# A change to a kernel

A Trainium2 kernel in Tile. Each change is traced through the code before it is run; then its result is given, and at the end why.

## The inputs

From the reference program:

~~~python
D_MODEL = 1024
BATCH = 1
SEQ = 256
DEPTH = 2
GRID_W = 64
CTX_LEN = 256
MIX_WIDTH = D_MODEL
FNET_WIDTH = MIX_WIDTH // 2
FNET_GROUPS = 4
FNET_GROUP_DIM = FNET_WIDTH // FNET_GROUPS
GLA_WIDTH = MIX_WIDTH - FNET_WIDTH
GLA_HEADS = 4
GLA_DV = GLA_WIDTH // GLA_HEADS
GLA_DK = GLA_DV // 2
GLA_QK = GLA_HEADS * GLA_DK
GATE_RANK = 16
GATE_NORMALIZER = 16.0
GLA_CHUNK = 64
D_FF = 2816
N_EXPERTS = 8
TOP_K = 2
EXPERT_FF = 3584
N_DENSE = (DEPTH + 1) // 2
N_MOE = DEPTH // 2
EPS = 1e-6
SPLIT_POINTS = (FNET_WIDTH,
                FNET_WIDTH + GLA_QK,
                FNET_WIDTH + 2 * GLA_QK,
                FNET_WIDTH + 2 * GLA_QK + GLA_WIDTH,
                FNET_WIDTH + 2 * GLA_QK + 2 * GLA_WIDTH,
                FNET_WIDTH + 2 * GLA_QK + 2 * GLA_WIDTH + GATE_RANK)
IN_WIDTH = FNET_WIDTH + 2 * GLA_QK + 2 * GLA_WIDTH + 2 * GATE_RANK
kernel_name = 'hybrid_fnet_gla_moe_dit'
_drawn_inputs = setup_inputs
def setup_inputs(seed: int = 0) -> dict:
    key = jax.random.key(seed)
    ks = jax.random.split(key, 26)
    nrm = lambda k, shape, s: jax.random.normal(k, shape, jnp.float32) * s
    D = D_MODEL
    return {
        'x': nrm(ks[0], (BATCH, SEQ, D), 1.0),
        'c': nrm(ks[1], (BATCH, D), 1.0),
        'ctx': nrm(ks[2], (BATCH, CTX_LEN, D), 1.0),
        'c_ctx': nrm(ks[3], (D,), 1.0),
        'w_mod': nrm(ks[4], (DEPTH, D, 6 * D), 0.5 * D ** -0.5),
        'b_mod': nrm(ks[5], (DEPTH, 6 * D), 0.02),
        'norm_mix_w': 1.0 + nrm(ks[6], (DEPTH, D), 0.02),
        'norm_ffn_w': 1.0 + nrm(ks[7], (DEPTH, D), 0.02),
        'w_in': nrm(ks[8], (DEPTH, D, IN_WIDTH), D ** -0.5),
        'w_gate_f': nrm(ks[9], (DEPTH, GATE_RANK, GLA_QK), GATE_RANK ** -0.5),
        'b_gate_f': nrm(ks[10], (DEPTH, GLA_QK), 0.5),
        'w_gate_b': nrm(ks[11], (DEPTH, GATE_RANK, GLA_QK), GATE_RANK ** -0.5),
        'b_gate_b': nrm(ks[12], (DEPTH, GLA_QK), 0.5),
        'gla_norm_w': 1.0 + nrm(ks[13], (DEPTH, GLA_DV), 0.02),
        'w_out': nrm(ks[14], (DEPTH, MIX_WIDTH, D), MIX_WIDTH ** -0.5),
        'ffn_w1': nrm(ks[15], (N_DENSE, D, D_FF), D ** -0.5),
        'ffn_w3': nrm(ks[16], (N_DENSE, D, D_FF), D ** -0.5),
        'ffn_w2': nrm(ks[17], (N_DENSE, D_FF, D), D_FF ** -0.5),
        'router_w': nrm(ks[18], (N_MOE, D, N_EXPERTS), D ** -0.5),
        'moe_w1': nrm(ks[19], (N_MOE, N_EXPERTS, D, EXPERT_FF), D ** -0.5),
        'moe_w3': nrm(ks[20], (N_MOE, N_EXPERTS, D, EXPERT_FF), D ** -0.5),
        'moe_w2': nrm(ks[21], (N_MOE, N_EXPERTS, EXPERT_FF, D), EXPERT_FF ** -0.5),
        'final_norm_w': 1.0 + nrm(ks[22], (D,), 0.02),
    }
def setup_inputs(seed=0):
    import zlib
    import numpy as np
    out = dict(_drawn_inputs(seed))
    spreads = {}
    factors = {'norm_mix_w': 4.62, 'norm_ffn_w': 3.311, 'gla_norm_w': 8.0, 'final_norm_w': 2.83}
    for name, (base, spread) in spreads.items():
        noise = np.random.default_rng([zlib.crc32(name.encode()), seed]).standard_normal(out[name].shape)
        drawn = base * np.exp(spread * noise) if base else spread * noise
        out[name] = __import__('jax').numpy.asarray(drawn.astype(out[name].dtype))
    for name, factor in factors.items():
        out[name] = (out[name] * factor).astype(out[name].dtype)
    return out
~~~

## The kernel

This version passes the check below. Parts that the changes do not touch are left out, as marked.

~~~python
import math
from contextlib import ExitStack
import numpy as np
import concourse.bass as bass
import concourse.tile as tile
from concourse import mybir
from concourse._compat import with_exitstack
F32 = mybir.dt.float32
F32R = mybir.dt.float32r
BF = mybir.dt.bfloat16
I32 = mybir.dt.int32
U32 = mybir.dt.uint32
AF = mybir.ActivationFunctionType
OP = mybir.AluOpType
PSUM = bass.MemoryType.PSUM
D = 1024
L = 256
KB = 8
DFF = 2816
NFB = DFF // 128
NE = 8
EFF = 3584
EPS = 1e-6
LEVELS = [1, 2, 4, 8, 16, 32, 64]
NRM, NHM, NLM, AHI, ALO = 11, 3, 2, 2, 1
LATER = 250
MA = 2
NHB = 4
TURNS = (128, 64, 128, 64, 128, 64, 128, 64)
# ... lines 30 to 35 stand in the diff
    ident = np.eye(128)
    tri1 = i[:, None] <= i[None, :]
    sq = np.stack([ident, np.ones((128, 128)), tri1], 1)
    masks = []
    for h in LEVELS:
        m = ((i[:, None] // (2 * h)) == (i[None, :] // (2 * h))) & ((i[:, None] // h) != (i[None, :] // h))
        masks.append(m)
    masks = np.stack(masks, 1).astype(np.int32)
    l = np.arange(L)
    ang = 2 * np.pi * ((l[:, None] * l[None, :]) % L) / L
    dl = np.concatenate([np.cos(ang), np.sin(ang)], 1).reshape(2, 128, 512).transpose(1, 0, 2)
    ang = 2 * np.pi * ((i[:, None] * i[None, :]) % 128) / 128
    s = 1.0 / math.sqrt(L * 128)
    dd = np.stack([np.cos(ang) * s, -np.sin(ang) * s], 1)
    f = np.float32
    i8 = np.arange(8)
    rt = np.concatenate([(i8[None, :] < i8[:, None]).reshape(-1), np.arange(1, 129), RANKS, TURNS, i8, 1024 * (i8 == 0)])
    return {
        "k_rt": np.ascontiguousarray(rt[None, :], f),
        "k_sq": np.ascontiguousarray(sq, f),
        "k_masks": np.ascontiguousarray(masks),
        "k_dl": np.ascontiguousarray(dl, f),
        "k_dd": np.ascontiguousarray(dd, f),
    }
@with_exitstack
def hybrid_kernel(ctx: ExitStack, tc: tile.TileContext, a: dict, out: bass.AP, dbg=None, upto="end"):
    nc = tc.nc
    dbg = dbg or {}
    def dump(name, src):
        if name in dbg:
            nc.sync.dma_start(dbg[name], src)
    consts = ctx.enter_context(tc.tile_pool(name="consts", bufs=1))
    modp = ctx.enter_context(tc.tile_pool(name="mods", bufs=1))
    ringp = ctx.enter_context(tc.tile_pool(name="rings", bufs=1, reuse_waits="tile"))
    turn = {"mraw": 0, "blk": 0}
    def ring(kind, i, dt):
        return ringp.tile([128, 4, 512], dt, name=f"{kind}{i}", tag=f"{kind}{i}")
    spots = [ring("rr", i, F32) for i in range(4)]
    def spot(i, n=1):
        return spots[i // 4][:, i % 4:i % 4 + n, :].rearrange("p a b -> p (a b)")
    def blk(dt=F32R):
        k = turn["blk"]
        turn["blk"] += 1
        if k % 2 == 0:
            turn["pair"] = ring("rb", k // 2 % 4, dt)
        assert turn["pair"].dtype == dt
        return turn["pair"][:, k % 2 * 2:k % 2 * 2 + 2]
    wp = ExitStack()
    cA = wp.enter_context(tc.tile_pool(name="constsA", bufs=1, reuse_waits="tile"))
# ... lines 85 to 87 left out
    def place_of(x, n, keep=False):
        if x in places:
            make, again = places[x].pop(0)
            if again and not keep:
                places[x].append((make, again - 1))
# ... lines 93 to 111 left out
    def split_unit(u, place=None):
        raw, shape = u
        with tc.high_priority():
            hi, lo = place or (place_of("hi", raw.shape[1]), place_of("lo", raw.shape[1]))
            ins = nc.scalar.activation(hi, raw, AF.Copy).ins
            behind(ins, W.pop("after", None))
            if place is None:
                W["last"] = ins
            nc.vector.tensor_tensor(lo, raw, hi.bitcast(F32), op=OP.subtract)
        return [x.rearrange("p (a b) -> p a b", a=shape[0]) for x in (hi, lo)]
    def wsrc(w2d, r0, nb, c0, cols):
        return w2d[r0:r0 + nb * 128, c0:c0 + cols].rearrange("(k p) c -> p k c", p=128)
    def mm3(ps, lh, ll, rh, rl, start, stop):
        nc.tensor.matmul(ps, lh, rh, start=start, stop=False)
        nc.tensor.matmul(ps, lh, rl, start=False, stop=False)
        nc.tensor.matmul(ps, ll, rh, start=False, stop=stop)
    tables = {"now": None, "load": None, "users": []}
    def behind(ins, other):
        if other is not None:
            tc.add_manual_dep(ins, other.name, mybir.DependencyInfo(mybir.DependencyClass.NoSync,
                                                                    mybir.DependencyReason.DATA))
    class InOrder:
        def __init__(self, engine):
            self.engine, self.last = engine, None
        def __getattr__(self, name):
            def call(*args, **kw):
                r = getattr(self.engine, name)(*args, **kw)
                behind(r.ins, self.last)
                self.last = r.ins
                return r
            return call
    dv, av = InOrder(nc.vector), InOrder(nc.scalar)
    def table_for(func):
        want = "silu_and_others" if func == AF.Silu else "natural_log_exp_and_others"
        if tables["load"] is None or tables["now"] != want:
# ... lines 147 to 150 left out
    def table_act(dst, src, func, **kw):
# ... lines 152 to 154 left out
        tables["users"].append(ins)
    def table_av(dst, src, func):
        table_for(func)
        ins = av.activation(dst, src, func).ins
        behind(ins, tables["load"])
        tables["users"].append(ins)
    cols = consts.tile([128, 56], F32, name="cols")
    nc.scalar.dma_start(cols, a["k_cols"])
# ... lines 163 to 168 left out
    ident, ones, tri1 = (sqc[:, j, :] for j in range(3))
# ... lines 170 to 178 left out
    pcol = cols[:, 16:50]
# ... lines 180 to 185 left out
        return ps0.tile([128, 512], F32, name="sc", tag="sc", bufs=4)
# ... lines 187 to 192 left out
    for s in range(2):
        xs = mx0.tile([128, 2, D], F32, name="xs", tag=("ul", "gs")[s])
        for t in range(2):
            xin.append(xs[:, t, :])
    def rstd_of(ss, pool, first=None):
        y = pool.tile([128, 1], F32, name="rsy", tag="rsy", bufs=4)
        v = pool.tile([128, 1], F32, name="rsv", tag="rsv", bufs=4)
        bias = epsc if first is None else first
# ... lines 201 to 207 left out
    def rstd_newton(ss, first, pool, i):
        v, w, y, t = (pool.tile([128, 1], F32, name=f"rn{j}", tag=f"rn{j}{i}") for j in range(4))
        nc.vector.scalar_tensor_tensor(v, ss, 1.0 / D, first, op0=OP.mult, op1=OP.add)
# ... lines 211 to 220 left out
    def norm_tile(xt, pool, bufs=2, junk=None):
        ss = cA.tile([128, 1], F32, name="ss", tag="ss", bufs=4)
        xn = xt if junk is not None else pool.tile([128, D], F32, name="xn", tag="xn", bufs=bufs)
        nc.scalar.activation(xn if junk is None else junk, xt, AF.Square, accum_out=ss)
# ... lines 225 to 227 left out
    def h_steps(xns, blks, acol, bcol, pool, tr, h32tag, off=0, mix=(0, 1)):
        for k2 in range(4):
            ps = tr([128, 512]).rearrange("p (j t) -> p j t", j=2)
            for j in range(2):
                kb = 2 * k2 + j
                for t in range(2):
                    nc.tensor.transpose(ps[:, j, t * 128:(t + 1) * 128],
                                        xns[t][:, kb * 128:(kb + 1) * 128], ident)
            for j in range(2):
# ... lines 237 to 245 left out
                else:
                    nc.scalar.activation(h32, ps[:, j, :], AF.Identity, scale=ak, bias=bk)
                    nc.scalar.activation(hi, h32, AF.Copy)
                W["dve"] = nc.vector.tensor_tensor(lo, h32, hi.bitcast(F32), op=OP.subtract).ins
            yield
    with tc.high_priority():
        table_act(cs, cols[:, 0:16], AF.Silu)
        nc.vector.tensor_copy(cst[:, :, 0:2], cs.rearrange("p (x k) -> p k x", x=2))
    nc.vector.tensor_copy(sel, ident.rearrange("p (c q) -> p c q", c=4)[:, :, 0:2])
# ... lines 255 to 264 left out
    for kb in range(KB):
# ... lines 266 to 276 left out
        if 0 < kb < 7:
            nc.tensor.matmul(idle, ident, raw[:, 0:512], start=True, stop=True)
    with tc.high_priority():
        nc.scalar.activation(rows[:, 0:256], mps[:, 0:256], AF.Copy)
# ... lines 281 to 301 left out
    def x_steps():
# ... lines 303 to 308 left out
        yield from h_first[1]
# ... lines 310 to 321 left out
    def mod_chunk(l, col, n_src, rows_out=None, cols_out=None):
        accs = []
        for x in range(n_src):
# ... lines 325 to 327 left out
            accs.append(acc)
# ... lines 329 to 338 left out
        for x in range(n_src):
            ps = small([128, 512])
            if rows_out is not None:
                nc.tensor.matmul(ps, ones, accs[x], start=True, stop=True)
                nc.scalar.activation(rows_out[x], ps, AF.Copy)
# ... lines 344 to 349 left out
    def g_mod(l, which, n_src):
        col = (2 if which == 1 else 5) * D
        if (l, which) == (1, 2):
            for hh in range(2):
                yield from mod_chunk(l, col + hh * 512, n_src, cols_out=[gcol[:, hh * 4:(hh + 1) * 4]])
# ... lines 355 to 357 left out
        for hh in range(2):
            yield from mod_chunk(l, col + hh * 512, n_src,
                                 rows_out=[g[:, hh * 512:(hh + 1) * 512] for g in gp[l, which]])
    def s_mod(l, which, n_src):
        mc = modp.tile([128, 2, 16], F32, name="modc", tag="modc", bufs=2)
        modc[l, which] = mc
        for ch in range(4):
            yield from mod_chunk(l, (0 if which == 0 else 3) * D + ch * 512, n_src,
                                 cols_out=[mc[:, x, ch * 4:(ch + 1) * 4] for x in range(n_src)])
    def pull(gen, n):
        for _ in range(n):
            if next(gen, StopIteration) is StopIteration:
# ... lines 370 to 373 left out
    def gate_weights(l, his, los):
        turn["mraw"] = 2
        raw = load_unit(wsrc(a["w_in"][l], 0, 8, L0, 32), (8, 32), ring="mraw")[0].rearrange("p (k d c) -> p k d c", k=8, d=2)
        for i in range(2):
# ... lines 378 to 380 left out
            flat = gin[i].rearrange("p k g c -> p (k g c)")
            with tc.high_priority():
                nc.scalar.activation(his[i], flat, AF.Copy)
                nc.vector.tensor_tensor(los[i], flat, his[i].bitcast(F32), op=OP.subtract)
        return [[x.rearrange("p (k c) -> p k c", k=4) for x in part] for part in (his, los)]
    def mixer(l, hb, mx, mxe, psp, cat, wl, h_next, mods):
        first = l == 0
        seqs = (0, 1) if first else (1,)
        coff = 0 if first else 256
# ... lines 390 to 393 left out
        def block(name, n, dt, tag=None):
            if first or n > 2:
# ... lines 396 to 405 left out
        def feat(c0, ncol, s0, sink):
            n = 512 - s0 * 256
            nb = ncol // 128
            ps = [psp.tile([128, 512], F32, name="mm", tag="mm", bufs=4) for _ in range(nb)]
            for qd in range(2):
                hi, lo = split_unit(load_unit(wsrc(w, qd * 512, 4, c0, ncol), (4, ncol)))
                for c in range(nb):
# ... lines 413 to 419 left out
        def gates_keys(seqs=(0, 1)):
# ... lines 421 to 423 left out
            if first:
                pull(h_next, 1)
            for s in range(2):
# ... lines 427 to 435 left out
                nc.scalar.activation(lfl[:, ts], ps[0][:, ts], AF.Identity, bias=cols[:, 50:51])
                for c in range(2):
                    for i in (0, nch[s] - 1):
                        nc.scalar.activation(ch[s][:, i, c * 256:(c + 1) * 256], ps[1 + c][:, ts], AF.Copy)
        def tok(c0, tiles, sink):
# ... lines 441 to 443 left out
            for qd in range(4):
                hi, lo = split_unit(load_unit(wsrc(w, qd * 256, 2, c0, 512), (2, 512)))
# ... lines 446 to 456 left out
            return psp.tile([128, 512], F32, name="sc", tag="sc", bufs=4)
# ... lines 458 to 474 left out
        def pick(s, rows, i, o, n, h, step):
            base = ch[s][rows, i, o:o + 1]
            return bass.AP(tensor=base.tensor, offset=base.offset,
                           ap=[list(base.ap[0]), [2 * h, n // (2 * h)], [step * 512 + h, 2], [1, h]])
# ... lines 479 to 485 left out
        def gla():
# ... lines 487 to 507 left out
            for s in seqs:
# ... lines 509 to 513 left out
                for r in range(2):
                    nc.scalar.activation(A[s][r], P[r], AF.Copy, scale=2.0)
            yield
            for lv, h in enumerate(LEVELS):
                for s in range(2):
                    if s in seqs:
                        km = kms.pop() if kms else mx.tile([128, 512], F32, name="km", tag="km", bufs=2)
                        nc.scalar.activation(km, pick(s, slice(0, 128), 0, 0, 512, h, 3), AF.Copy)
# ... lines 522 to 528 left out
            def between(s):
# ... lines 530 to 532 left out
                for r in range(2):
                    nc.scalar.activation(X[s][r], P[r], AF.Copy)
            if first:
# ... lines 536 to 539 left out
            for dr in range(2):
                tp = bank()
                for c in range(2):
                    for t in range(2):
                        o = (c * 2 + t) * 128
                        nc.tensor.transpose(tp[:, o:o + 128], ch[0][:, dr * (nch[0] - 1), c * 256 + t * 128:c * 256 + (t + 1) * 128],
                                            ident)
                nc.scalar.activation(kt[dr].rearrange("p c t x -> p (c t x)"), tp, AF.Copy)
# ... lines 548 to 563 left out
            for s in seqs:
# ... lines 565 to 589 left out
                for r in range(2):
                    sqs.append(temp())
                    nc.scalar.activation(sqs[r], os_[r], AF.Square)
                yield
                for r in range(2):
                    rs = temp()
                    rss.append(rs)
# ... lines 597 to 602 left out
                for r in range(2):
# ... lines 604 to 608 left out
                    for j in range(2):
# ... lines 610 to 613 left out
                        nc.scalar.activation(hi, yj, AF.Copy)
                        nc.vector.tensor_tensor(lo, yj, hi.bitcast(F32), op=OP.subtract)
                yield
        def fourier():
            pend = None
            def along_group(s, g, vh, vl):
# ... lines 620 to 626 left out
                nc.scalar.activation(hi, p2, AF.Copy)
                nc.vector.tensor_tensor(lo, p2, hi.bitcast(F32), op=OP.subtract)
            for s in seqs:
                for g in range(4):
# ... lines 631 to 637 left out
                    nc.scalar.activation(vh, ps, AF.Copy)
# ... lines 639 to 645 left out
        s0 = 0 if first else 1
        def sink_q(c, ps):
            for s in seqs:
                nc.scalar.activation(q[s][:, c, :], ps[:, (s - sb) * 256:(s - sb + 1) * 256], AF.Copy, scale=0.125)
        def sink_v(t, ps):
            nc.scalar.activation(v[t // 2][:, t % 2, :], ps, AF.Copy)
        def sink_u(t, ps):
            t -= 2 * sb
            nc.scalar.activation(uh[:, t, :], ps, AF.Copy)
            nc.vector.tensor_tensor(ul[:, t, :], ps, uh[:, t, :].bitcast(F32), op=OP.subtract)
        def sink_g(c0):
            def f(c, ps):
                nc.scalar.activation(gs[:, :, c0 + c, :], ps.rearrange("p (s t) -> p s t", t=256), AF.Copy)
            return f
        G = gla()
        tl = (0, 1, 2, 3) if first else (2, 3)
        for i, _ in enumerate(gates_keys()):
            if i > (-1 if first else 1):
# ... lines 664 to 667 left out
        qgate.append(1)
# ... lines 669 to 671 left out
        vgate.append(1)
        for c0 in range(2):
            for _ in feat(G0 + c0 * 256, 256, s0, sink_g(2 * c0)):
                pull(G, 1)
                pull(mods, 1)
        gate.append(1)
# ... lines 678 to 690 left out
    def w_out(l, cat, seqs, psp, resid, gx, tmp, coff, half, step=None, last=None):
# ... lines 692 to 699 left out
        def add(ps, s, t, hh):
# ... lines 701 to 704 left out
            half(t, hh)
        for s in seqs:
            tiles = (2 * s, 2 * s + 1)
            for hh in range(2):
                pss = {t: psp.tile([128, 512], F32, name="mm", tag="mm", bufs=4) for t in tiles}
                if hh and last:
                    us = []
                    for qd in range(4):
                        us.append(unit(hh, qd, last["place"]() if qd == 3 else None))
                        if step:
                            step()
                        products(pss[tiles[0]], us[qd], tiles[0], qd)
                    add(pss[tiles[0]], s, tiles[0], hh)
                    for qd in range(4):
                        products(pss[tiles[1]], us[qd], tiles[1], qd)
                        if qd in last:
                            last[qd]()
                    add(pss[tiles[1]], s, tiles[1], hh)
                    continue
                for qd in range(4):
                    if step:
                        step()
                    u = unit(hh, qd)
                    if last:
                        last["split"](qd)
# ... lines 730 to 741 left out
    def constants():
# ... lines 743 to 746 left out
        behind(nc.scalar.activation(dl_h, dlr, AF.Copy).ins, W["act"])
        nc.vector.tensor_tensor(dl_l, dlr, dl_h.bitcast(F32), op=OP.subtract)
        nc.scalar.activation(dd_h, ddr, AF.Copy)
        nc.vector.tensor_tensor(dd_l, ddr, dd_h.bitcast(F32), op=OP.subtract)
    def mods0():
        yield from constants()
        yield from g_mod(0, 1, 2)
        yield from s_mod(0, 1, 2)
# ... lines 755 to 768 left out
        some = [hbp.tile([128, 2, 512], F32R, name="hbk") for _ in range(4)]
# ... lines 770 to 774 left out
    ff = tc.alloc_tile_pool(name="ff", bufs=1, side="right", reuse_waits="tile")
# ... lines 776 to 780 left out
    class Norms:
        def __init__(self, l, which, mc, pool, junk, tr=None, blks=None, off=(0, 256)):
            self.cols = lambda s: acols(l, which, mc, 1 - s)
            self.pool, self.junk, self.tr, self.blks, self.off = pool, junk, tr, blks, off
            self.ss, self.ys, self.gens = {}, {}, []
        def half(self, t, hh):
# ... lines 787 to 797 left out
        def start(self, s, pool=None, xns=None, **h32tag):
# ... lines 799 to 801 left out
            self.gens.append(h_steps(xns, self.blks, *self.cols(s), pool or self.pool, lambda sh: self.tr(sh),
                                     h32tag or {"tag": "h32", "bufs": 3}, off=self.off[s], mix=(0, 0, 1)))
        def step(self):
# ... lines 805 to 813 left out
    w_out(0, cat0, (0, 1), ps0, resid, gp[0, 1],
          lambda: ff.tile([128, 512], F32, name="tm", tag="tm", bufs=2), 0, n2.half, n2.step)
# ... lines 816 to 829 left out
    def mods1():
        yield from g_mod(0, 2, 2)
        yield from s_mod(1, 0, 2)
        yield from g_mod(1, 1, 1)
        yield from s_mod(1, 1, 1)
        yield from g_mod(1, 2, 1)
# ... lines 836 to 838 left out
    before = rt[:, 0:64].rearrange("p (e f) -> p e f", e=8)
    iota = rt[:, 64:192]
    ranks, rooms, names, ahead0 = (rt[:, 192 + 8 * i:200 + 8 * i] for i in range(4))
    rw = hbp.tile([128, KB, NE], F32, name="rw", bufs=1)
    nc.gpsimd.dma_start(rw, a["router_w"][0].rearrange("(k p) e -> p k e", p=128))
    rwa = hbp.tile([128, KB, NE], F32, name="rwa", bufs=1)
    lgb = hbp.tile([128, NE], F32, name="lgb", bufs=1)
    lg = hbp.tile([128, 2, NE], F32, name="lg", bufs=1)
# ... lines 847 to 858 left out
    def gated(p1, p3):
        sil = ff.tile([128, 512], F32, name="sil", tag="sil", bufs=2)
        table_act(sil, p1, AF.Silu)
        nc.vector.tensor_mul(sil, sil, p3)
        hb_ = blk()
        nc.scalar.activation(hb_[:, 0, :], sil, AF.Copy)
        nc.vector.tensor_tensor(hb_[:, 1, :], sil, hb_[:, 0, :].bitcast(F32), op=OP.subtract)
        return hb_
    groups = [(0, 8), (8, 8), (16, 6)]
    for gi, (f0, nf) in enumerate(groups):
        hT = []
        first = []
        if gi == 0:
            first = [(up_weights(f, n), up_bank()) for f, n in ((0, "ffn_w1"), (0, "ffn_w3"), (1, "ffn_w1"))]
            for w, p in first:
                up(p, w, CTX)
            while n2.step():
                pass
        for f in range(f0, f0 + nf):
            pp = []
            for n in ("ffn_w1", "ffn_w3"):
                if first:
                    w, p = first.pop(0)
# ... lines 882 to 885 left out
                pp.append(p)
            hT.append(gated(*pp))
            pull(m1, 2)
        last = gi == 2
        if last:
# ... lines 891 to 897 left out
            nc.vector.tensor_mul(rwa, rw, AXM[0][:, :, None].to_broadcast([128, KB, NE]))
            nc.vector.tensor_mul(rw, rw, AXM[1][:, :, None].to_broadcast([128, KB, NE]))
            nc.vector.tensor_reduce(lgb, rw.rearrange("p k e -> p e k"), axis=mybir.AxisListType.X, op=OP.add)
            lgbp = small(None)[:, :NE]
            nc.tensor.matmul(lgbp, ones, lgb, start=True, stop=True)
            nc.vector.tensor_copy(lgb, lgbp)
        for tiles in (((0, 1), (2, 3)) if last else ((0, 1, 2, 3),)):
            for hh in range(2):
                cc = slice(hh * 512, (hh + 1) * 512)
                pss = {t: psF.tile([128, 512], F32, name="y", tag="y", bufs=4) for t in tiles}
                for j0 in range(0, nf, 2):
                    if n1:
                        n1.step()
                    hi, lo = split_unit(load_unit(wsrc(a["ffn_w2"][0], (f0 + j0) * 128, 2, hh * 512, 512), (2, 512)))
                    for t in tiles:
                        ts = slice(t * 128, (t + 1) * 128)
                        for j in range(2):
                            mm3(pss[t], hT[j0 + j][:, 0, ts], hT[j0 + j][:, 1, ts], hi[:, j, :], lo[:, j, :],
                                j0 + j == 0, j0 + j == nf - 1)
                        if j0 + 2 == nf:
# ... lines 918 to 920 left out
                            if last:
                                n1.half(t, hh)
# ... lines 923 to 928 left out
    assert not n1.step()
# ... lines 930 to 939 left out
    ps1 = tc.alloc_tile_pool(name="ps1", bufs=1, space=PSUM, reuse_waits="tile")
    def small(shape):
        return ps1.tile([128, 512], F32, name="sc", tag="sc", bufs=4)
    cats1 = {}
    def cat1(kb):
        if kb not in cats1:
            pair = hbp.tile([128, 2, 2, 256], F32R, name="hbk")
            k0 = kb - kb % 2
            cats1.update({k0: pair[:, 0], k0 + 1: pair[:, 1]})
# ... lines 949 to 957 left out
    def logits(t, hh):
        if hh == 0:
            lgp[t] = small(None)[:, :NE]
        ps = small(None)
        for j in range(4):
            c0 = hh * 512 + j * 128
            nc.tensor.transpose(ps[:, j * 128:(j + 1) * 128], resid[t][:, c0:c0 + 128], ident)
        xT = mx1e()
        nc.scalar.activation(xT, ps, AF.Copy)
# ... lines 967 to 998 left out
    def gather_first(t):
        if t == 0:
            g0.extend(ps1.tile([128, 512], F32, name="g0", tag="mm", bufs=4) for _ in range(2))
# ... lines 1002 to 1005 left out
    def router_half(t, hh):
        nM.half(t, hh)
        routing.append(logits(t, hh))
# ... lines 1009 to 1016 left out
    def moe_up(wn, i, c0, cols, k0, nk):
        return load_unit(wsrc(expert(wn, i), k0 * 128, nk, c0, cols), (nk, cols))
# ... lines 1019 to 1023 left out
    held = dict(places)
    places.clear()
    def split_ahead(qd):
        i, part = qd // 2, slice(qd % 2 * 1024, (qd % 2 + 1) * 1024)
        W["after"] = W["last"]
# ... lines 1029 to 1068 left out
    mo = tc.alloc_tile_pool(name="moe", bufs=1, side="right", reuse_waits="tile")
    mb = tc.alloc_tile_pool(name="moeb", bufs=1, side="right", reuse_waits="tile")
# ... lines 1071 to 1075 left out
    HG = {0: tokens(0)}
# ... lines 1077 to 1087 left out
    hgh, hgl = HG[0]
    h32 = [mb.tile([128, 4, 128], F32, name="h32", tag="ys", bufs=2) for _ in range(2)]
    for turn_ in range(2):
        for eng in range(2):
            for j in range(4):
# ... lines 1093 to 1097 left out
                else:
                    W["after"] = av.activation(hgh[:, kb, :], pj, AF.Identity, scale=ak, bias=bk).ins
# ... lines 1100 to 1102 left out
    dv.tensor_mul(comb, comb, selm)
    dv.tensor_reduce(den, comb, axis=mybir.AxisListType.X, op=OP.add)
    dv.reciprocal(den, den)
    dv.tensor_mul(comb, comb, den[:, :, None].to_broadcast([128, 2, 8]))
    ps1.release()
    psM = ctx.enter_context(tc.tile_pool(name="psM", bufs=1, space=PSUM, reuse_waits="tile"))
    cntp = psM.tile([128, 512], F32, name="cntp", tag="sc", bufs=6 - NHB)[:, :16].rearrange("p (t e) -> p t e", t=2)
    ybank = psM.tile([128, 512], F32, name="y", tag="y", bufs=2)
    whole = modp.tile([128, 10], I32, name="whole")
    def scps():
        return psM.tile([128, 512], F32, name="sc", tag="sc", bufs=6 - NHB)
    acc = []
    turns = modp.tile([128, 6, 8], F32, name="turns")
    def plan():
        nc.tensor.matmul(cntp, ones, selm, start=True, stop=True)
        yield
        sc = [mo.tile([128, 6, 8, 8], F32, name="plan", tag="sil", bufs=2) for _ in range(2)]
        by, c1, c2 = sc[0], sc[1][:, 0], sc[1][:, 1]
        key, rk = sc[1][:, 2, 0], sc[1][:, 2, 1]
        src = sc[1][:, 3].rearrange("p a b -> p (a b)")[:, 0:48].rearrange("p (r e) -> p r e", r=6)
        dv.tensor_copy(src[:, 5], cntp[:, 0, :])
        dv.tensor_add(src[:, 5], src[:, 5], cntp[:, 1, :])
        dv.tensor_copy(src[:, 0:2], pm)
        dv.tensor_copy(src[:, 2:4], comb)
        dv.tensor_copy(src[:, 4], names)
        dv.tensor_add(key, src[:, 5], ahead0)
        yield
        ke, kf = key[:, :, None].to_broadcast([128, 8, 8]), key[:, None, :].to_broadcast([128, 8, 8])
        dv.tensor_tensor(c1, kf, ke, op=OP.is_gt)
        dv.tensor_tensor(c2, kf, ke, op=OP.is_equal)
        dv.tensor_mul(c2, c2, before)
        dv.tensor_add(c1, c1, c2)
        dv.tensor_reduce(rk, c1, axis=mybir.AxisListType.X, op=OP.add)
        yield
        dv.tensor_tensor(c1, rk[:, None, :].to_broadcast([128, 8, 8]), ranks[:, :, None].to_broadcast([128, 8, 8]),
                         op=OP.is_equal)
        for r in range(6):
            dv.tensor_mul(by[:, r], c1, src[:, r, None, :].to_broadcast([128, 8, 8]))
        dv.tensor_reduce(turns, by, axis=mybir.AxisListType.X, op=OP.add)
        yield
        dv.tensor_copy(whole[:, 0:8], turns[:, 4])
        dv.tensor_tensor(key, turns[:, 5], rooms, op=OP.subtract)
        dv.tensor_reduce(rk[:, 0:1], key, axis=mybir.AxisListType.X, op=OP.max)
        dv.tensor_reduce(rk[:, 1:2], src[:, 5], axis=mybir.AxisListType.X, op=OP.max)
        dv.tensor_scalar(rk[:, 0:1], rk[:, 0:1], 0.0, None, op0=OP.max)
        dv.tensor_copy(whole[:, 8:10], rk[:, 0:2])
    gates = []
    fws = []
    def expert_pass(base, rooms_of, number, PM, CB):
# ... lines 1152 to 1157 stand in the diff
            for t in range(2):
                dv.tensor_scalar(oh[:, t], iota, PM(t, e), nM.ys[2 + t], op0=OP.is_equal, op1=OP.mult)
            yield
            HG[e] = tokens(e)
            for k4 in range(2):
                ps = scps()
                for j in range(4):
                    kb = 4 * k4 + j
                    for t in range(2):
                        nc.tensor.matmul(ps[:, j * 128:(j + 1) * 128], resid[2 + t][:, kb * 128:(kb + 1) * 128],
                                         oh[:, t, :], start=(t == 0), stop=(t == 1))
                yield
                h32 = mb.tile([128, 4, 128], F32, name="h32", tag="ys", bufs=2)
                hgh, hgl = (x[:, 4 * k4:4 * k4 + 4, :] for x in HG[e])
                for j in range(4):
                    kb = 4 * k4 + j
                    av.activation(h32[:, j, :], ps[:, j * 128:(j + 1) * 128], AF.Identity,
                                  scale=AXM[0][:, kb:kb + 1], bias=AXM[1][:, kb:kb + 1])
                av.activation(hgh, h32, AF.Copy)
                yield
                dv.tensor_tensor(hgl, h32, hgh.bitcast(F32), op=OP.subtract)
        def gather_group(es):
            es = sorted(es, key=lambda e: rooms_of[e])
            starts, n = {}, 0
            for e in es:
                starts[e] = n
                n += rooms_of[e]
            i = es[0] // 4
            oh = (rxp, mo)[i].tile([128, 2, n], F32R, name="ohg", tag=f"ohg{i}")
            for e in es:
                cols_ = slice(starts[e], starts[e] + rooms_of[e])
                OH[e] = oh[:, :, cols_].bitcast(F32)
                for t in range(2):
                    dv.tensor_scalar(oh[:, t, cols_], iota[:, 0:rooms_of[e]], PM(t, e), None, op0=OP.is_equal)
            yield
            ns = sum(short(e) for e in es)
            hs = mb.tile([128, KB, ns, 64], F32, name="hgs", tag=f"hgs{i}")
            longs = [e for e in es if not short(e)]
            for k, e in enumerate(es[:ns]):
                HG[e] = hs[:, :, k, :]
            for e in longs:
                hg = mb.tile([128, 2, KB, 128], F32R, name="hg", tag=f"hg{e // 2 % 2}")
                HG[e] = hg[:, 0], hg[:, 1]
            for k2 in range(4):
                fc = slice(k2 * 256, (k2 + 1) * 256)
                xh, xl = (mb.tile([128, 2, 256], F32R, name=x, tag="ys", bufs=2) for x in ("xh", "xl"))
                for t in range(2):
                    av.activation(xh[:, t], resid[2 + t][:, fc], AF.Copy, scale=nM.ys[2 + t])
                    dv.scalar_tensor_tensor(xl[:, t], resid[2 + t][:, fc], nM.ys[2 + t], xh[:, t].bitcast(F32),
                                            op0=OP.mult, op1=OP.subtract)
                yield
                for j in range(2):
                    kb = 2 * k2 + j
                    jc = slice(j * 128, (j + 1) * 128)
                    ps = scps()
                    for x in (xh, xl):
                        for t in range(2):
                            nc.tensor.matmul(ps[:, :n], x[:, t, jc], oh[:, t, :], start=(x is xh and t == 0),
                                             stop=(x is xl and t == 1))
                    yield
                    ak, bk = AXM[0][:, kb:kb + 1], AXM[1][:, kb:kb + 1]
                    av.activation(hs[:, kb].rearrange("p a b -> p (a b)"), ps[:, :ns * 64], AF.Identity, scale=ak, bias=bk)
                    h32 = mo.tile([128, 2, 128], F32, name="h32", tag="oht")
                    for k, e in enumerate(longs):
                        pe_ = ps[:, starts[e]:starts[e] + 128]
                        av.activation(HG[e][0][:, kb, :], pe_, AF.Identity, scale=ak, bias=bk)
                        dv.tensor_scalar(h32[:, k], pe_, ak, bk, op0=OP.mult, op1=OP.add)
                        dv.tensor_tensor(HG[e][1][:, kb, :], h32[:, k], HG[e][0][:, kb, :].bitcast(F32), op=OP.subtract)
        def add_rows(e, hh, t, ps):
            if not acc:
                acc.append(mb.tile([128, 2, D], F32, name="macc", tag="macc"))
            to = acc[0][:, t, hh * 512:(hh + 1) * 512]
            if e == 0 and base == 0:
# ... lines 1231 to 1233 left out
            if e == NE - 1:
                squared(t, hh)
        def finish(e, y):
            oh = OH[e]
            gated = base > 0 or e == NE - 1
            ps = scps()
            for t in range(2):
                tc_ = slice(t * 128, (t + 1) * 128)
                if short(e):
                    for o in (0, 64):
                        nc.tensor.matmul(ps[o:o + 64, tc_], oh[:, t, :], ident, start=True, stop=True)
                else:
                    nc.tensor.transpose(ps[:, tc_], oh[:, t, :], ident)
            def high(hh):
                yh, yl = (mb.tile([128, 512], F32R, name=n, tag="ys", bufs=2) for n in ("yh", "yl"))
                av.activation(yh, y[hh], AF.Copy)
                return yh, yl
            if not gated and not short(e):
                yh, yl = high(0)
                yield
            oht = mo.tile([128, 256], F32 if gated or short(e) else F32R, name="oht", tag="oht")
            dv.tensor_scalar(oht, ps[:, 0:256], 0.0, None, op0=OP.is_gt)
            o = [oht[:, t * 128:(t + 1) * 128] for t in range(2)]
            if short(e):
                ys = mb.tile([128, 512], F32, name="yg", tag="ys", bufs=2)
                for hh in range(2):
# ... lines 1260 to 1262 left out
                    elif hh == 0:
                        av.activation(ys, y[0], AF.Copy)
                yield
                for t in range(2):
                    ps = [scps() for _ in range(2)]
# ... lines 1268 to 1275 left out
            if gated:
                yield
                for hh in range(2):
                    yh = mb.tile([128, 512], F32, name="yg", tag="ys", bufs=2)
                    dv.tensor_mul(yh, y[hh], gates[0][:, hh * 512:(hh + 1) * 512])
                    yield
                    ps = [scps() for _ in range(2)]
                    for t in range(2):
                        nc.tensor.matmul(ps[t], o[t], yh, start=True, stop=True)
                    for t in range(2):
                        add_rows(e, hh, t, ps[t])
                    yield
                return
            for hh in range(2):
                dv.tensor_tensor(yl, y[hh], yh.bitcast(F32), op=OP.subtract)
                if hh == 0:
                    yield
                else:
                    for t in range(2):
                        yield
                        add_rows(e, 0, t, ps[t])
                    yield
                ps = [scps() for _ in range(2)]
                for t in range(2):
                    nc.tensor.matmul(ps[t], o[t], yh, start=True, stop=False)
                    nc.tensor.matmul(ps[t], o[t], yl, start=False, stop=True)
                if hh == 0:
                    yh, yl = high(1)
                yield
            for t in range(2):
                add_rows(e, 1, t, ps[t])
                yield
        def gate_rows():
            if gates:
                return
            gates.append(place_of("raw", D, keep=True))
            for hh in range(2):
                dg = mb.tile([128, 4, 128], F32, name="dg", tag="ys", bufs=2)
                for j in range(4):
                    k = 4 * hh + j
                    dv.tensor_scalar(dg[:, j, :], ident, gcol[:, k:k + 1], None, op0=OP.mult)
                yield
                ps = scps()
                nc.tensor.matmul(ps, ones, dg.rearrange("p a b -> p (a b)"), start=True, stop=True)
                yield
                av.activation(gates[0][:, hh * 512:(hh + 1) * 512], ps, AF.Copy)
                yield
        def residual():
            for t in range(2):
                for cc in (slice(0, 512), slice(512, 1024)):
                    dv.tensor_mul(acc[0][:, t, cc], acc[0][:, t, cc], gates[0][:, cc])
                    yield
                    dv.tensor_add(acc[0][:, t, cc], acc[0][:, t, cc], resid[2 + t][:, cc])
                    yield
# ... lines 1330 to 1366 stand in the diff
            for b in range(cols // 512):
                ps = scps()
                for f in range(4):
                    i = 4 * b + f
                    o = i // step * (cols // 2) + i % step
                    nc.tensor.transpose(ps[:, f * 128:(f + 1) * 128], flat[:, o:o + 127 * step + 1:step], ident)
                yield
                ps4 = ps.rearrange("p (f s) -> p f s", f=4)
                hi, lo = (ht[:, x, 4 * b:4 * b + 4] for x in range(2))
                av.activation(hi, ps4, AF.Copy)
# ... lines 1377 to 1393 stand in the diff
                    bc = slice(b * 512, (b + 1) * 512)
                    for j in range(nk):
                        kb = k0 + j
                        nc.tensor.matmul(H[i][b], hgh[:, kb, :], hi[:, j, bc], start=(kb == 0), stop=False)
                        nc.tensor.matmul(H[i][b], hgh[:, kb, :], lo[:, j, bc], start=False, stop=False)
                    for j in range(nk):
                        kb = k0 + j
                        nc.tensor.matmul(H[i][b], hgl[:, kb, :], hi[:, j, bc], start=False, stop=(kb == 7))
# ... lines 1402 to 1410 stand in the diff
                ht = HT[e, c]
                for j in range(nj):
                    on, off = first and j == 0, last and j == nj - 1
                    for hh in range(2):
                        xc = slice(hh * 512, (hh + 1) * 512)
                        if short(e):
                            nc.tensor.matmul(Y[e][0][hh * 64:hh * 64 + 64], ht[:, j0 + j, half], hi[:, j, xc],
                                             start=on, stop=off)
                        else:
                            f = half * step + j0 + j
                            mm3(Y[e][hh], ht[:, 0, f, :], ht[:, 1, f, :], hi[:, j, xc], lo[:, j, xc], on, off)
                return then
            def load():
                r0 = c0 + half * (cols // 2)
                rows = expert("moe_w2", number(e))[r0:r0 + cols // 2].rearrange("(p s) d -> p s d", s=step)
# ... lines 1426 to 1453 stand in the diff
            for _ in gather(0):
                pass
        todo, his, ahead, todo_done = steps(), [], [], []
        def fill():
            while len(his) + len(ahead) < AHI:
                load, products, whole_ = next(todo, (None, None, None))
                if load is None:
                    if not todo_done:
                        todo_done.append(1)
                        fws.append(place_of("raw", D))
                        src = bass.AP(tensor=a["final_norm_w"].tensor, offset=a["final_norm_w"].offset,
                                      ap=[[0, 128], [1, D]])
                        behind(nc.sync.dma_start(fws[-1], src).ins, W["load"])
                    break
                u = units.pop(0) if units else load()
                if isinstance(u, tuple):
                    raw, shape = u
                    hi = None
                    if not whole_:
                        hi = place_of("hi", raw.shape[1])
                        with tc.high_priority():
                            behind(av.activation(hi, raw, AF.Copy).ins, W.pop("after", None))
                    u = raw, shape, hi
                his.append((u, products))
            while his and len(ahead) < ALO:
                u, products = his.pop(0)
                if isinstance(u, tuple):
                    raw, shape, hi = u
                    parts = [raw, raw]
                    if hi is not None:
                        lo = place_of("lo", raw.shape[1])
                        with tc.high_priority():
                            dv.tensor_tensor(lo, raw, hi.bitcast(F32), op=OP.subtract)
                        parts = [hi, lo]
                    u = [x.rearrange("p (a b) -> p a b", a=shape[0]) for x in parts]
                ahead.append((u, products))
        fill()
        while ahead:
            (hi, lo), products = ahead.pop(0)
            then = products(hi, lo)
            fill()
            while behind_work and not pull(behind_work[0], 1):
                behind_work.pop(0)
            if then:
                then()
            for g in chunks:
                next(g, None)
    ssf = modp.tile([128, 2, 2], F32, name="ssf")
# ... lines 1502 to 1511 left out
    def output():
        gens = [rstd_newton(ssf[:, t, 1:2], ssf[:, t, 0:1], modp, t) for t in range(2)]
        yf = list(zip(*gens))[-1]
        for hh in range(2):
            cc = slice(hh * 512, (hh + 1) * 512)
            for t in range(2):
# ... lines 1518 to 1520 left out
                else:
                    nc.scalar.activation(res[t][:, cc], res[t][:, cc], AF.Copy, scale=yf[t])
# ... lines 1523 to 1525 left out
    def number(e):
        if e not in kept:
            kept[e] = nc.values_load(whole[0:1, e:e + 1], engines=[SP], min_val=0, max_val=NE - 1,
                                     skip_runtime_bounds_check_because="a sum of 0 to 7, each once, times a one-hot row")
        return kept[e]
    def by_turn(t, e):
# ... lines 1532 to 1534 left out
    expert_pass(0, TURNS, number, by_turn,
                lambda t, e: comb[:, t, 0:1] if e == 0 else turns[:, 2 + t, e:e + 1])
    output()
    if upto != "nofb":
        for column, room, base in ((8, 0, 0), (9, 128, 128)):
            over = nc.values_load(whole[0:1, column:column + 1], min_val=0, max_val=256)
            with tc.If(over > room):
                tables.update(load=None, users=[])
                expert_pass(base, (128,) * NE, lambda e: e, by_number, lambda t, e: comb[:, t, e:e + 1])
# ... lines 1544 to 1546 left out
    mo.release()
# ... lines 1548 to 1551 left out
def kernel(**inputs):
    import concourse.bacc as bacc
    from concourse.bass_utils import run_bass_kernel_spmd
# ... lines 1555 to 1557 left out
    cols = np.concatenate([np.reshape(inputs[n], (-1, 128)) for n in
                           ("c", "c_ctx", "norm_mix_w", "norm_ffn_w", "gla_norm_w")] + [np.zeros((6, 128), np.float32)])
    cols[50, 16::32] = 1
    arrays["k_cols"] = np.ascontiguousarray(cols.T)
    gw = np.zeros((4, 32, 2, 128), np.float32)
    for g in range(4):
        d, half = "fb"[g // 2], slice(g % 2 * 128, g % 2 * 128 + 128)
        gw[g, :16] = np.swapaxes(inputs["w_gate_" + d][:, :, half], 0, 1)
        gw[g, 16] = inputs["b_gate_" + d][:, half]
# ... lines 1567 to 1574 left out
~~~

## The check

Each version is built for the chip and then run in the instruction-level simulator with its race detector on. The run must end, and the outputs must be finite and agree with the reference within bounds. A version can fail by a data race, a semaphore race, a deadlock, NaN or inf, wrong values, a read of memory that it has not written, or a refusal by the build. The simulator fills memory that was never written with NaN and refuses most reads of bytes that still belong to an earlier tile. Tile gives a tile its slot at its first write; tiles of one tag take their slots in the order in which the code first writes them, while other ready work may be reordered; a deadlock over slots is found when the kernel is built. The race detector takes semaphore waits and drains, with what follows from them, as order. Queue order serves between TensorE's matmuls and transposes, except in the row-tile case below; on another engine it does not order a compute instruction's write after an earlier compute instruction's read, whatever the distance. It also counts as data races, when nothing orders them, two engines on one PSUM bank and 32-partition quadrant, reads included; two matmuls from different row tiles of one tiling mode into one bank and quadrant; and two Pool instructions in which different Q7 cores both read or both write the same 16 partitions, the cores being counted from each operand's start partition. A wait on an engine's compute instruction covers its earlier compute instructions. Most reads of SBUF or PSUM bytes last written under another tensor's name are refused, padding included.

## Change 1, to the kernel above

~~~diff
--- before.py
+++ after.py
@@ -30,6 +30,8 @@
 LONG, SHORT = iter((0, 1, 2, 3)), iter((4, 5, 6, 7))
 RANKS = [next(LONG) if n == 128 else next(SHORT) for n in TURNS]
 CHUNKS = [(0, 1024), (1024, 1024), (2048, 1024), (3072, 512)]
+WIDE = [(0, 2048), (2048, 1536)]
+WIDE_END = [(0, 2048), (2048, 1024), (3072, 512)]
 U0, Q0, K0, V0, G0, L0 = 0, 512, 768, 1024, 1536, 2048
 def host_consts():
     i = np.arange(128)
@@ -1152,6 +1154,8 @@
         OH = {0: oh0}
         behind_work = []
         short = lambda e: rooms_of[e] == 64
+        def chunks_of(e):
+            return CHUNKS if not short(e) else WIDE_END if e == NE - 1 else WIDE
         def gather(e):
             OH[e] = (mo if e % 2 else rxp).tile([128, 2, 128], F32, name="oh", tag=f"ohg{1 if e % 2 else 0}")
             oh = OH[e]
@@ -1330,37 +1334,41 @@
         H, Y, HT, chunks = {}, {}, {}, []
         if base or PM is not by_turn:
             dv.last = av.last = None
+        def part_of(e, c, b):
+            return min(512, chunks_of(e)[c][1] // (2 if short(e) else 1) - 512 * b)
         def gate(e, c):
             HT[e, c] = sil = mo.tile([128, 2, 512], F32, name="sil", tag="sil", bufs=2)
-            n = min(512, CHUNKS[c][1] // (2 if short(e) else 1))
             for b, h in enumerate(H[0]):
+                n = part_of(e, c, b)
                 table_av(sil[:, b, :n], h[:, :n], AF.Silu)
         def chunk(e, c):
-            sil, cols = HT[e, c], CHUNKS[c][1]
+            sil, cols = HT[e, c], chunks_of(e)[c][1]
             step = cols // 256
-            n = min(512, cols // (2 if short(e) else 1))
             for b, h in enumerate(H[1]):
+                n = part_of(e, c, b)
                 dv.tensor_mul(sil[:, b, :n], sil[:, b, :n], h[:, :n])
-            if c == 2 and e == NE - 1 and base == 0:
-                behind_work.append(residual())
             if c == 2 and e + 1 < NE and PM is not by_turn:
                 behind_work.append(gather(e + 1))
             if e == NE - 1 and c == 1 and base == 0:
-                behind_work.append(gate_rows())
+                behind_work.extend([gate_rows(), residual()])
             if e == 0 and c == 0 and PM is by_turn:
                 behind_work.append(plan())
-            if PM is by_turn and (e, c) in ((0, 1), (3, 1)):
+            if PM is by_turn and (e, c) in ((0, 1), (3, 0)):
                 behind_work.append(gather_group(range(1, 4) if e == 0 else range(4, 8)))
             yield
             flat = sil.rearrange("p b c -> p (b c)")
             if short(e):
                 yield
-                ps = scps()
-                for j in range(step):
-                    nc.tensor.transpose(ps[:, j * 128:(j + 1) * 128], flat[:, j:cols // 2:step], ident)
-                yield
-                ht = mo.tile([128, 4, 2, 64], F32, name="hts", tag="ht", bufs=2)
-                av.activation(ht[:, :step].rearrange("p j h s -> p (j h s)"), ps[:, :step * 128], AF.Copy)
+                ht = mo.tile([128, 8, 2, 64], F32, name="hts", tag="ht", bufs=2)
+                for j0 in range(0, step, 4):
+                    if j0:
+                        yield
+                    ps = scps()
+                    n = min(4, step - j0)
+                    for j in range(n):
+                        nc.tensor.transpose(ps[:, j * 128:(j + 1) * 128], flat[:, j0 + j:cols // 2:step], ident)
+                    yield
+                    av.activation(ht[:, j0:j0 + n].rearrange("p j h s -> p (j h s)"), ps[:, :n * 128], AF.Copy)
                 HT[e, c] = ht
                 return
             ht = mo.tile([128, 2, 8, 128], F32R, name="ht", tag="ht", bufs=2)
@@ -1377,17 +1385,19 @@
                 dv.tensor_tensor(lo, ps4, hi.bitcast(F32), op=OP.subtract)
             HT[e, c] = ht
         def up(e, c, i, k0, nk, then):
-            c0, cols = CHUNKS[c]
+            c0, cols = chunks_of(e)[c]
             def products(hi, lo):
-                nb = 1 if short(e) else cols // 512
+                nb = -(-cols // (1024 if short(e) else 512))
                 if k0 == 0:
                     H[i] = [psM.tile([128, 512], F32, name="h", tag="h", bufs=NHB) for _ in range(nb)]
                 if short(e):
-                    n = cols // 2
                     for j in range(nk):
-                        for x in range(2):
-                            nc.tensor.matmul(H[i][0][x * 64:x * 64 + 64, :n], HG[e][:, k0 + j, :],
-                                             hi[:, j, x * n:(x + 1) * n], start=(k0 + j == 0), stop=(k0 + j == 7))
+                        for b in range(nb):
+                            n = part_of(e, c, b)
+                            for x in range(2):
+                                o = x * cols // 2 + 512 * b
+                                nc.tensor.matmul(H[i][b][x * 64:x * 64 + 64, :n], HG[e][:, k0 + j, :], hi[:, j, o:o + n],
+                                                 start=(k0 + j == 0), stop=(k0 + j == 7))
                     return then
                 hgh, hgl = HG[e]
                 for b in range(nb):
@@ -1402,9 +1412,9 @@
                 return then
             return (lambda: moe_up(("moe_w1", "moe_w3")[i], number(e), c0, cols, k0, nk)), products, short(e)
         def down(e, c, half, j0, nj, then):
-            c0, cols = CHUNKS[c]
+            c0, cols = chunks_of(e)[c]
             step = cols // 256
-            first, last = c == 0 and half == 0 and j0 == 0, c == len(CHUNKS) - 1 and half == 1 and j0 + nj == step
+            first, last = c == 0 and half == 0 and j0 == 0, c == len(chunks_of(e)) - 1 and half == 1 and j0 + nj == step
             def products(hi, lo):
                 if first:
                     Y[e] = [psM.tile([128, 512], F32, name="y", tag="y", bufs=2) for _ in range(1 if short(e) else 2)]
@@ -1426,28 +1436,28 @@
                 return load_unit(rows[:, j0:j0 + nj], (nj, D))
             return load, products, short(e)
         def downs(e, c, nj, then):
-            step = CHUNKS[c][1] // 256
+            step = chunks_of(e)[c][1] // 256
             for half in range(2):
                 for j0 in range(0, step, nj):
                     yield down(e, c, half, j0, nj, then if half and j0 + nj == step else None)
         def steps():
-            end = len(CHUNKS) - 1
+            end = [len(chunks_of(e)) - 1 for e in range(NE)]
             for e in range(NE):
-                for c, (c0, cols) in enumerate(CHUNKS):
-                    small_ = e == NE - 1 and c == end
+                for c, (c0, cols) in enumerate(chunks_of(e)):
+                    small_ = e == NE - 1 and c == end[e]
                     nk = (1024 if small_ else 2048) // cols
                     for i in range(2):
                         for k0 in range(0, KB, nk):
                             then = (lambda e=e, c=c: chunks.append(chunk(e, c))) if i else lambda e=e, c=c: gate(e, c)
                             yield up(e, c, i, k0, nk, then if k0 + nk == KB else None)
                     if e or c:
-                        prev = (e, c - 1) if c else (e - 1, end)
+                        prev = (e, c - 1) if c else (e - 1, end[e - 1])
                         yield from downs(*prev, 1 if small_ else 2, None if c else
                                          lambda p=e - 1: behind_work.append(finish(p, Y[p])))
             def finished():
                 for _ in finish(NE - 1, Y[NE - 1]):
                     pass
-            yield from downs(NE - 1, end, 1, finished)
+            yield from downs(NE - 1, end[NE - 1], 1, finished)
         if base:
             dv.tensor_scalar(pm, pm, -float(base), None, op0=OP.add)
         if PM is not by_turn:
~~~

### Trace

1. Hunks in order.
 - Adds tables `WIDE` and `WIDE_END`.
 - `chunks_of(e)`: long experts (even e, since `TURNS` alternates 128, 64) keep `CHUNKS`. Experts 1, 3, 5 take `WIDE`, and expert 7 takes `WIDE_END`.
 - `part_of`, `gate` and `chunk`: the width is now per bank b. The triggers for residual and gather_group move. The short transposes become a loop with more yields, over tag `sc` in PSUM. `hts` grows to [128,8,2,64], tag `ht`.
 - `up`: short experts use up to 2 `h` banks per i.
 - `down`, `downs`, `steps`: chunk counts are per expert.

2. Do the widths agree? For 2048, cols//2 = 1024, so the parts are 512 and 512 and nb = 2. For 1536 the half is 768, so the parts are 512 and 256 and nb = 2. For 1024 there is one part of 512, for 512 one of 256. For a long expert at 1024, `part_of` gives 512 and 512, and nb = -(-1024//512) = 2. The last moving slice for 1536 is x=1, b=1: o = 768+512 = 1280, up to 1536. That is the end of the row.

3. Does `start` harm another group? b selects the bank and x the partitions 0-63 or 64-127. The Trainium skill says `first_mm` clears one bank over the written quadrants, so each of the four groups keeps its own bits. Each output is at most 512 fp32, one bank. The `h` tag has NHB = 4 slots: 2 for i=0 and 2 for i=1, the same as a long expert's 1024 chunk. `gate` reads the first pair and the first step of `chunk` the second. This closes.

4. Are the transposes indexed correctly? For 1536, `sil[:, 0, :512]` and `sil[:, 1, :256]` are adjacent in `flat`, giving 0..767. With step 6, j0+j = 5 reads 5..767, which is 128 columns. For 2048, step 8 over 1024 also gives 128. Row p*step+j matches `"(p s) d -> p s d"`. Pieces are n = 4,4 or 4,2, at most one bank. `hts` is 4096 B, while the other `ht` tile is 2*8*128*4 = 8192 B, so the slot does not grow.

5. Is every expert's contraction whole? Short ups have nk = 2048//2048 = 1 and 2048//1536 = 1, so k0 runs 0..7. Downs for step 8 make 4 units per half, for step 6 they make 3. The units have 2048, 1536 or 1024 columns. How the left-out `place_of` and `load_unit` handle 1536 is not printed, so nothing is concluded there.

6. Is `HT[e, c]` ready for its downs? A short wide chunk now takes six `next` calls. Its downs come after the previous chunk's downs and the next chunk's ups, so the final assignment is earlier. At expert 7's end, step is 2 and four calls suffice within the 8 units of downs(7,1). This closes.

7. The new yields let a second `sc` bank interleave with `finish`. The `sc` tag in `psM` has `bufs=6 - NHB` = 2. Take e = 1, c = 0 (cols 2048, step 8). Each iteration of the main loop runs products, `fill`, one pull of `behind_work`, `then`, and then one `next` on each chunk.
 - Last up(1,0): `chunk(1,0)` is appended and takes call 1.
 - downs(0,3) has step 2 and nj 2, so two units, D1 and D2. D1: call 2. D2: `finish(0)` is appended, and call 3 transposes into bank C1.
 - U1, the first up of (1,1): `finish` step 1 transposes `oh` into F1, and `high(0)` writes yh0. Then call 4 copies C1 and reaches the new `if j0: yield`.
 - U2: `finish` step 2 reads F1 by `dv.tensor_scalar(oht, ...)` and writes yl0. Then call 5 transposes into C2.
 - U3: `finish` step 3 takes `ps = [scps() for _ in range(2)]`, G0 and G1, does the matmuls with yh0 and yl0, and calls `high(1)`. Then call 6 is the `av.activation` that reads C2.
 Could another item in `behind_work` delay `finish(0)`? `plan` and `gather_group(range(1, 4))` were queued at (0,0) and (0,1). The group must have produced HG[1] before up(1,0), so the queue is empty by then.

8. Who frees G1's slot? First writes of tag `sc` go C1, F1, C2, G0, G1. C1 and F1 are freed in U1 and U2. C2 takes one slot and G0 the other, so G1 must wait for the read of C2 at call 6.

9. Can call 6 go ahead? It is issued through `av`, whose `InOrder` wrapper places each instruction behind the previous one with `behind(r.ins, self.last)`. The previous one is the activation inside `high(1)`, as `finish` is pulled before the chunks. That activation first writes a new `yh` of tag `ys`, `bufs=2`. The two slots hold yh0 and yl0. Both are read by `nc.tensor.matmul(ps[t], o[t], yh, ...)` and the `yl` one, for t = 0 and t = 1, and t = 1 writes G1.

10. The chain is therefore: G1's matmul waits for the C2 read; the C2 read stands behind `high(1)` on `av`; `high(1)` waits for yh0's release; yh0's release waits for G1's matmul. Can reordering open it? The manual edge fixes the `av` order, and slots of a tag follow code order. Before the change, call 4 was the last: C1 was read in U1, and no chunk bank was live when G0 and G1 were taken.

11. Other places briefly. In expert 3 the group gather is now queued at (3,0), ahead of `finish(2)`, so that overlap differs. `gate_rows` then `residual` keeps its order in the list, with `gates` filled before `residual` reads it. Expert 7 keeps its small final units.

12. Weighing: shapes, bank bounds and data mapping hold in every place traced. The slot cycle of steps 8 to 10 depends on no timing, because it is made of fixed slot order and manual edges, and it is met for expert 1 while the kernel is being built. The forecast is a deadlock over slots of `sc` and `ys`.

Verdict before the run: it deadlocks (chance of passing: 6 in 100).

### Result

The version deadlocked.

~~~text
DeadlockException: Deadlock detected!
Tile yh_7760 (needed by I-7762, InstActivation from kernel.py::140) is waiting for a slot of tag 'ys' of pool 'moeb' (bufs=2); all of that tag's slots are held by yh_7730, yl_7731.
Tile sc_7755 (needed by I-7758, InstMatmult from kernel.py::1304) is waiting for a slot of tag 'sc' (without tag= or offset=, a tile's tag is its name) of pool 'psM' (bufs=2); all of that tag's slots are held by sc_7743, sc_7754.
Tile rr0_7998 (needed by I-7999, InstDMACopy from kernel.py::104) is waiting for a slot of tag 'rr0' (without tag= or offset=, a tile's tag is its name) of pool 'rings' (bufs=1); all of that tag's slots are held by rr0_7866.
If the tiles on a line above must be live at the same time, raise bufs= for their tag or give some of them another tag.
  line 1581, in kernel: with tile.TileContext(nc) as tc:
~~~

## Trying a fix

Steps 7 to 10 found it: sc_7743 is C2 and sc_7754 is G0, so sc_7755 (G1) gets no slot; yh_7760, needed by I-7762, is `high(1)`, stopped by yh_7730 and yl_7731, and C2's copy stands behind it on `av`.

~~~diff
--- before.py
+++ after.py
@@ -1362,11 +1362,10 @@
                 ht = mo.tile([128, 8, 2, 64], F32, name="hts", tag="ht", bufs=2)
                 for j0 in range(0, step, 4):
-                    if j0:
-                        yield
                     ps = scps()
                     n = min(4, step - j0)
                     for j in range(n):
                         nc.tensor.transpose(ps[:, j * 128:(j + 1) * 128], flat[:, j0 + j:cols // 2:step], ident)
-                    yield
+                    if not j0:
+                        yield
                     av.activation(ht[:, j0:j0 + n].rearrange("p j h s -> p (j h s)"), ps[:, :n * 128], AF.Copy)
                 HT[e, c] = ht
~~~

Call 4 now copies C1, transposes C2 and copies C2, before `finish` takes G0 and G1; C2 can reuse C1's slot, and both copies precede `high(1)` on `av`. The chunk ends after four calls, as before the change. In expert 3, `finish(2)` after the 14 pulls of the group still reads Y[2] before Y[3] is needed. The main remaining risk is the unprinted handling of 1536-column units and raw places. Chance of passing: 82 in 100.

The patched version passed the check.

The patched version passes, so the slot cycle is gone and no later fault showed in the check; it was not run on a chip. The patch cures the fault by issuing the read of the second bank earlier. The wide chunks and two-bank `h` groups stay. It gives up the calls that spread the two pieces over separate units. The long branch already holds at most one bank at a time. The patch is one hunk with two edits, the `yield` taken out and the `yield` made conditional.

## Why change 1 failed

The deciding rule is that slots of one tag are filled in code order, while manual edges fix the order on `av`; the first part comes from the check's text, the second from `InOrder`. A bank's read must therefore be issued before anything on that chain that waits for a later bank which needs its slot. Before the change, a short chunk held one bank, from call 3 to call 4, and its copy preceded the two-bank request of `finish`.

On a chip. The build stops while the instructions are being ordered, so no program exists and nothing reaches a chip.

The trace in hindsight. The forecast of a deadlock was right, and steps 7 to 10 decided it. Six calls, the two units of downs(0,3), and the order C1, F1, C2, G0, G1 all recount correctly.

Step 5 is false for expert 7. "Short ups have nk = 2048//2048 = 1 and 2048//1536 = 1, so k0 runs 0..7" leaves out `WIDE_END`: 1024 columns give nk = 2048//1024 = 2, and the final 512 give 1024//512 = 2, so k0 goes 0, 2, 4, 6. Its doubt about 1536-column units in the left-out `place_of` and `load_unit` is settled by the patched version, which keeps them and passes. The trace did not foresee the `rr0` wait.

To carry over. When a `yield` is added to a generator that shares a PSUM tag with another, list the interleaved calls and check that the read freeing each bank is issued, on its chained engine queue, before any instruction that waits for a tile the other generator can release only after getting that bank.
